# A change to a kernel

A Trainium2 kernel in raw Bass. Each change is traced through the code before it is run; then its result is given, and at the end why.

## The inputs

From the reference program:

~~~python
D_MODEL = 1024
BATCH = 1
SEQ = 1024
DEPTH = 1
DEC_BATCH = 8
DEC_SEQ = 16
PAST_LEN = 512
CHUNK = 64
Q_BLOCK = 128
EPS = 1e-6
D_FF = 2816
MLA_HEADS = 8
Q_LORA = 384
KV_LORA = 256
NOPE_DIM = 64
ROPE_DIM = 32
MLA_V_DIM = 64
ROPE_THETA = 10000.0
FOX_HEADS = 8
FOX_HEAD_DIM = 64
FOX_W = FOX_HEADS * FOX_HEAD_DIM
MIX_W = MLA_HEADS * MLA_V_DIM + FOX_W
IN_COLS = Q_LORA + KV_LORA + ROPE_DIM + 3 * FOX_W + FOX_HEADS
kernel_name = "mla_fox_macaron_streaming_step"
_drawn_inputs = setup_inputs
def setup_inputs(seed: int = 0) -> dict:
    key = jax.random.key(seed)
    ks = jax.random.split(key, 32)
    f32 = jnp.float32
    def nrm(k, shape, scale=1.0):
        return jax.random.normal(k, shape, f32) * scale
    def gain(k, n):
        return 1.0 + 0.02 * jax.random.normal(k, (DEPTH, n), f32)
    return {
        "x_prompt": nrm(ks[0], (BATCH, SEQ, D_MODEL)),
        "x_sample": nrm(ks[1], (DEC_BATCH, DEC_SEQ, D_MODEL)),
        "cache_mla_ckv": nrm(ks[2], (DEPTH, DEC_BATCH, PAST_LEN, KV_LORA)),
        "cache_mla_krope": nrm(ks[3], (DEPTH, DEC_BATCH, PAST_LEN, ROPE_DIM)),
        "cache_fox_k": nrm(ks[4], (DEPTH, DEC_BATCH, PAST_LEN, FOX_HEADS, FOX_HEAD_DIM)),
        "cache_fox_v": nrm(ks[5], (DEPTH, DEC_BATCH, PAST_LEN, FOX_HEADS, FOX_HEAD_DIM)),
        "cache_fox_logf": jax.nn.log_sigmoid(3.0 + nrm(ks[6], (DEPTH, DEC_BATCH, PAST_LEN, FOX_HEADS))),
        "g_ffn1_pre": gain(ks[7], D_MODEL),
        "g_ffn1_post": gain(ks[8], D_MODEL),
        "w_ffn1_gu": nrm(ks[9], (DEPTH, D_MODEL, 2 * D_FF), D_MODEL ** -0.5),
        "w_ffn1_down": nrm(ks[10], (DEPTH, D_FF, D_MODEL), D_FF ** -0.5),
        "g_mix_pre": gain(ks[11], D_MODEL),
        "g_mix_post": gain(ks[12], D_MODEL),
        "w_in": nrm(ks[13], (DEPTH, D_MODEL, IN_COLS), D_MODEL ** -0.5),
        "b_forget": 3.0 + 0.1 * nrm(ks[14], (DEPTH, FOX_HEADS)),
        "g_q_latent": gain(ks[15], Q_LORA),
        "w_q_up": nrm(ks[16], (DEPTH, Q_LORA, MLA_HEADS * (NOPE_DIM + ROPE_DIM)), Q_LORA ** -0.5),
        "g_kv_latent": gain(ks[17], KV_LORA),
        "w_kv_up": nrm(ks[18], (DEPTH, KV_LORA, MLA_HEADS * (NOPE_DIM + MLA_V_DIM)), KV_LORA ** -0.5),
        "w_out": nrm(ks[19], (DEPTH, MIX_W, D_MODEL), MIX_W ** -0.5),
        "g_ffn2_pre": gain(ks[20], D_MODEL),
        "g_ffn2_post": gain(ks[21], D_MODEL),
        "w_ffn2_gu": nrm(ks[22], (DEPTH, D_MODEL, 2 * D_FF), D_MODEL ** -0.5),
        "w_ffn2_down": nrm(ks[23], (DEPTH, D_FF, D_MODEL), D_FF ** -0.5),
    }
def setup_inputs(seed=0):
    import zlib
    import numpy as np
    out = dict(_drawn_inputs(seed))
    spreads = {}
    factors = {'g_ffn1_pre': 3.283,
     'g_ffn1_post': 4.945,
     'g_mix_post': 11.92,
     'g_q_latent': 8.0,
     'g_kv_latent': 3.02,
     'g_ffn2_pre': 21.505,
     'g_ffn2_post': 34.792,
     'cache_fox_logf': 4.089}
    for name, (base, spread) in spreads.items():
        noise = np.random.default_rng([zlib.crc32(name.encode()), seed]).standard_normal(out[name].shape)
        drawn = base * np.exp(spread * noise) if base else spread * noise
        out[name] = __import__('jax').numpy.asarray(drawn.astype(out[name].dtype))
    for name, factor in factors.items():
        out[name] = (out[name] * factor).astype(out[name].dtype)
    return out
~~~

## The kernel

This version passes the check below. Parts that the changes do not touch are left out, as marked.

~~~python
import numpy as np
import concourse.bass as bass
from concourse import mybir
from contextlib import ExitStack
F32, F32R, BF16 = mybir.dt.float32, mybir.dt.float32r, mybir.dt.bfloat16
ACT, ALU, AX = mybir.ActivationFunctionType, mybir.AluOpType, mybir.AxisListType
P = 128
D = 1024
KD = D // P
SEQ, DECB, DECT, PAST = 1024, 8, 16, 512
T = SEQ + DECB * DECT
TT = T // P
PT = SEQ // P
TG, GN = 3, T // 3
FF = 2816
FC = FF // P
FB = 2
NB = FC // FB
EPS = 1e-6
HALF = 512
# ... lines 21 to 29 left out
                def _(pool):
                    for s in self.sems:
                        pool.sem_clear(s)
        return self.ctx.__exit__(*e)
    def sb(self, name, shape, dt=F32):
        return self.ctx.enter_context(self.nc.sbuf_tensor(f"{self.tag}_{name}", shape, dt))
    def ps(self, name, shape, dt=F32):
        return self.ctx.enter_context(self.nc.psum_tensor(f"{self.tag}_{name}", shape, dt))
    def sem(self, name):
        self.sems.append(self.ctx.enter_context(self.nc.semaphore(f"{self.tag}_{name}")))
        return self.sems[-1]
    def block(self):
        return self.nc.Block()
def plain(ap):
    return ap.bitcast(F32)
# ... lines 45 to 47 left out
    return pe.matmul(out, w_lo, x_hi, start=False, stop=last)
class Region:
    def __init__(self, nc, tag, start, size):
        self.nc, self.tag, self.at, self.end = nc, tag, start, start + size
    def take(self, name, shape, dt=F32):
        size = int(np.prod(shape[1:])) * 4
        assert self.at + size <= self.end
        part = self.nc.alloc_sbuf_tensor_at(f"{self.tag}_{name}", shape, dt, offset=self.at)
        self.at += size
        return part
class Boundary:
    def __init__(self, k, name, acc, acc_ready, ident, xT_hi, xT_lo, post, pre, buffers, flips):
        self.acc, self.acc_ready, self.ident, self.xT_hi, self.xT_lo = acc, acc_ready, ident, xT_hi, xT_lo
        self.post, self.pre, self.flips = post, pre, flips
# ... lines 62 to 64 left out
        self.steps = TT + (self.lag + 2 if pre else 0)
# ... lines 66 to 73 left out
            [k.sem(f"{name}_{n}_{m}") for m in ("post", "pre")] for n in ("squared", "mean_ok", "root_ok", "rstd_ok", "normed")]
        self.by_dve = 0 if pre is not None else 2
        self.summed, self.stored, self.flipped, self.hi_ok, self.lo_ok = [k.sem(f"{name}_{n}") for n in ("summed", "stored", "flipped", "hi_ok", "lo_ok")]
# ... lines 77 to 85 left out
    def load_and_store(self, sp, end=TT, start=0):
# ... lines 87 to 160 left out
def feed_forward(nc, tag, ident, acc, xT_hi, xT_lo, w_gu, w_down, gu_raw, gu_in, rows_of, entry_pre, exit_post, exit_pre, load_next):
    with Tools(nc, tag) as k:
        starts = {}
        def buffer(name, shape, dt=F32):
# ... lines 165 to 170 left out
        gu_hi = [buffer(f"gu_hi{j}", [P, KD, 2 * P], F32R) for j in range(FB)]
        gu_lo = [buffer(f"gu_lo{j}", [P, KD, 2 * P], F32R) for j in range(FB)]
# ... lines 173 to 184 left out
        hi_ok = k.sem("hi_ok")
        W = FB + 1
        lo_ok = k.sem("lo_ok")
# ... lines 188 to 191 left out
        a_hi_ok = k.sem("a_hi_ok")
        a_lo_ok = k.sem("a_lo_ok")
# ... lines 194 to 199 stand in the diff
        def row_there(act, t):
            if rows_of:
# ... lines 202 to 204 left out
        entry = Boundary(k, "entry", acc, row_there, ident, xT_hi, xT_lo, None, entry_pre,
# ... lines 206 to 210 left out
        with k.block() as block:
            @block.sync
            def _(sp):
                def gate_up(i, ahead, j):
                    sp.wait_ge(lo_ok, i * W + (ahead * W + j + 1))
                    load_gate_up(sp, gu_raw[j], w_gu, bass.ds(i * FB + (ahead * FB + j), 1), gu_in[j])
# ... lines 217 to 236 left out
            def _(pool):
                def gate_up(i, ahead, j):
                    pool.wait_ge(hi_ok, i * W + (ahead * W + j + 1))
                    pool.tensor_tensor(gu_lo[j][:, :, :], gu_raw[j][:, :, :], plain(gu_hi[j][:, :, :]), ALU.subtract).then_inc(lo_ok, 1)
                def down(i):
# ... lines 242 to 248 stand in the diff
                    for j in range(FB):
                        gate_up(i, 1, j)
                down(LAST)
                for s in range(TT):
                    leave.pool(pool, s)
            @block.scalar
            def _(act):
                def gate_up(i, ahead, j):
                    act.wait_ge(gu_in[j], i * 32 + (ahead * 32 + 32))
                    act.wait_ge(gu_ready, i * GU + (ahead * GU + TG * (j + 1)))
                    act.activation(gu_hi[j][:, :, :], gu_raw[j][:, :, :], ACT.Copy).then_inc(hi_ok, 1)
                def units(i):
                    for j in range(FB):
                        for g in range(TG):
# ... lines 263 to 266 left out
                            act.activation(a_hi[:, j, g * GN:g * GN + GN], prod[:, u % 2, :], ACT.Copy).then_inc(a_hi_ok, 1)
                        if j == 0:
# ... lines 269 to 279 stand in the diff
                        gate_up(i, 1, j)
                units(LAST)
                for s in range(leave.steps):
                    leave.act(act, s)
            @block.vector
            def _(dve):
                def units(i):
                    for j in range(FB):
                        for g in range(TG):
# ... lines 289 to 292 left out
                            dve.tensor_tensor(a_lo[:, j, g * GN:g * GN + GN], prod[:, u % 2, :], plain(a_hi[:, j, g * GN:g * GN + GN]),
                                              ALU.subtract).then_inc(a_lo_ok, 1)
                def down(i, t, first=False):
                    for h in range(2):
                        m = 2 * t + h
                        dst = acc[:, t, h * HALF:h * HALF + HALF]
                        dve.wait_ge(down_ready, i * DU + (1 + m + 1))
                        if first:
                            dve.tensor_copy(dst, down_ps[:, m % DR, :]).then_inc(added, 1)
                        else:
# ... lines 303 to 310 stand in the diff
                with dve.Fori(1, LAST) as i:
                    units(i)
# ... lines 313 to 319 left out
                        leave.dve(dve, s - 1)
            @block.tensor
# ... lines 322 to 333 stand in the diff
                            last.then_inc(gu_ready, 1)
                        between(s)
                def down(i, t):
                    if t == 0:
                        pe.wait_ge(lo_ok, i * W + (W + W))
                    pe.wait_ge(a_lo_ok, i * GU + ((FB - 1) * TG + t * P // GN + 1))
# ... lines 340 to 373 left out
QL, KVL, ROPE, NOPE, VD = 384, 256, 32, 64, 64
H = 8
FW = H * 64
QW = NOPE + ROPE
# ... lines 378 to 380 left out
QC, KC = QL // P, KVL // P
KH = KD // 2
def load_in_group(sp, raw, w_in, columns, loaded):
    src = w_in.rearrange("(k p) n -> p k n", p=P)
    for h in range(2):
        at = 0
# ... lines 387 to 389 left out
def input_projection(nc, tag, w_in, raw, raw_at, first_in, xT_hi, xT_lo, fox_rows, cq, ckv, gate):
    cols = [[(FOX_AT + n * FW, FW)] for n in range(3)] + [[(0, QL), (GATE_AT, H)], [(QL, KVL + ROPE)]]
    width = [sum(w for _, w in c) for c in cols]
    NG = len(cols)
    R = 3
    with Tools(nc, tag) as k:
        stage = k.sb("stage", [P, R, HALF])
        k.sb("before_raw", [P, (raw_at - nc.sbuf_base) // 4])
        assert nc.sbuf_base == raw_at
        k.sb("raw_place", [P, 2 * KH * HALF])
# ... lines 400 to 402 left out
        w_at = [first_in] + [[k.sem(f"w_at{n}{h}") for h in range(2)] for n in range(1, NG)]
        hi_ok = k.sem("hi_ok")
        lo_ok = k.sem("lo_ok")
# ... lines 406 to 411 left out
            def _(sp):
                for n in range(NG):
                    if n + 1 < NG:
                        sp.wait_ge(lo_ok, KD * n + KD)
                        load_in_group(sp, raw, w_in, cols[n + 1], w_at[n + 1])
                    if n < 3:
                        for t in range(TT):
                            sp.wait_ge(taken, R + n * TT + t + 1)
                            sp.dma_start(fox_rows[n, t * P:t * P + P, :], stage[:, t % R, :]).then_inc(stored[t % R], 16)
                for s in range(R):
                    sp.wait_ge(stored[s], 3 * TT // R * 16)
            @block.scalar
            def _(act):
                for n in range(NG):
                    for c in range(KD):
                        h, kk = divmod(c, KH)
                        if kk == 0:
                            act.wait_ge(w_at[n][h], 16 * len(cols[n]))
                        if n:
                            act.wait_ge(piece_used, (n - 1) * (KD - 1) + c + 1) if c < KD - 1 else act.wait_ge(tile_ok, n * TT)
                        act.activation(hi[h][:, kk, 0:width[n]], raw[h][:, kk, 0:width[n]], ACT.Copy).then_inc(hi_ok, 1)
# ... lines 433 to 473 left out
def latents(nc, tag, ident, cq, ckv, gate, g_q, g_kv, b_forget, w_q_up, w_kv_up, cos_sin, q_rows, kv_rows, region, krope, logf, ckv_out, krope_out, logf_out):
    R = 3
# ... lines 476 to 489 left out
        flip = k.ps("flip", [P, 4, HALF])
        prod = k.ps("prod", [P, 4, HALF])
        w_at = [k.sem(f"w_at{n}") for n in range(2)]
        consts_in, w_hi, w_q_lo, w_kv_lo, squared, mean_ok, root_ok, rstd_ok, normed, flipped, hi_ok, lo_ok, made, taken, rotated, roped = [
            k.sem(n) for n in ("consts_in", "w_hi", "w_q_lo", "w_kv_lo", "squared", "mean_ok", "root_ok", "rstd_ok", "normed", "flipped", "hi_ok", "lo_ok",
                               "made", "taken", "rotated", "roped")]
# ... lines 496 to 503 left out
            def _(sp):
                sp.dma_start(gq_bc[:, :], g_q.partition_broadcast(P)).then_inc(consts_in, 16)
                sp.dma_start(gkv_bc[:, :], g_kv.partition_broadcast(P)).then_inc(consts_in, 16)
                sp.dma_start(bf_bc[:, :], b_forget.partition_broadcast(P)).then_inc(consts_in, 16)
                sp.dma_start(cs[:, :, :, :], cos_sin).then_inc(consts_in, 16)
                sp.dma_start(q_raw[:, :, :], w_q_up.rearrange("(k p) n -> p k n", p=P)).then_inc(w_at[0], 16)
                sp.dma_start(kv_raw[:, :, :], w_kv_up.rearrange("(k p) n -> p k n", p=P)).then_inc(w_at[1], 16)
                sp.wait_ge(key_roped, 2)
                sp.dma_start(krope_out.rearrange("(t p) n -> p t n", p=P), krope[:, :, :]).then_inc(stored, 16)
                sp.wait_ge(gated, 1)
                sp.dma_start(logf_out.rearrange("(t p) n -> p t n", p=P), logf[:, :, :]).then_inc(stored, 16)
                sp.wait_ge(normed, 2 * TT)
                sp.dma_start(ckv_out.rearrange("(t p) n -> p t n", p=P), ckv[:, :, 0:KVL]).then_inc(stored, 16)
                sp.wait_ge(stored, 48)
            @block.gpsimd
            def _(pool):
                pool.wait_ge(w_hi, 1)
                pool.tensor_tensor(q_lo[:, :, :], q_raw[:, :, :], plain(q_hi[:, :, :]), ALU.subtract).then_inc(w_q_lo, 1)
# ... lines 522 to 649 left out
KROWS = NM + PT
HALVES = SEQ // HALF
HT = HALF // P
# ... lines 653 to 656 left out
MAX_AT = {2: (0, 1), 3: (2, 3), 4: (4,), 5: (5,), 6: (6,), 7: (7,)}
ROWS_AT = {8: 0, 9: 1}
# ... lines 659 to 665 stand in the diff
        v_st = [k.sb(f"v_st{b}", [P, PT, VD + 1]) for b in range(2)]
        qT_hi = [k.sb(f"qT_hi{b}", [KROWS, SEQ], F32R) for b in range(2)]
        qT_lo = [k.sb(f"qT_lo{b}", [KROWS, SEQ], F32R) for b in range(2)]
# ... lines 669 to 675 left out
        scores = k.ps("scores", [P, 2, HALF])
# ... lines 677 to 690 left out
        pv_ok = k.sem("pv_ok")
# ... lines 692 to 694 left out
        def prep_parts(b, r):
            st, hi, lo = (q_st, qT_hi, qT_lo) if r % 2 == 0 else (k_st, kT_hi, kT_lo)
# ... lines 697 to 702 stand in the diff
                    pool.memset(nmax[b][:, :, :], 0.0).then_inc(cleared, 1)
                    pool.memset(v_st[b][:, :, VD:VD + 1], 1.0).then_inc(cleared, 1)
                if load_count:
                    pool.wait_ge(loaded, load_count * 16)
                with pool.Fori(0, PAIRS) as i:
                    for b in range(2):
                        pool.wait_ge(prepared, i * (2 * PREP) + (b + 1) * PREP)
                        stage_head(pool, i * 2 + b, q_st[b], k_st[b], staged)
                        pool.wait_ge(pv_ok, i * (2 * NCH) + (b + 1) * NCH)
                        pool.tensor_copy(v_st[b][:, :, 0:VD], v_of(i * 2 + b)).then_inc(v_staged, 1)
# ... lines 713 to 796 left out
            def _(pe):
# ... lines 798 to 867 left out
                with pe.Fori(0, PAIRS - 1) as i:
                    for b in range(2):
# ... lines 870 to 887 stand in the diff
        k_decay = k.sb("k_decay", [P, PT, H, 2])
        with Tools(nc, "cumsum") as c:
            within = c.ps("within", [P, PT, H])
# ... lines 891 to 894 left out
            before = c.sb("before", [P, PT, H])
# ... lines 896 to 898 left out
                def _(pe):
                    every = logf[:, 0:PT, :]
                    pe.matmul(within[:, :, :], tri, every, start=True, stop=True)
                    pe.matmul(totals[:, :, :], ones, every, start=True, stop=True).then_inc(summed, 1)
# ... lines 903 to 919 left out
        def stage(pool, n, q_st, k_st, done):
            pool.tensor_copy(q_st[:, :, 0:64], rows[0][:, :, bass.ds(n * 64, 64)]).then_inc(done, 1)
            pool.tensor_copy(q_st[:, :, 64:66].unsqueeze(2), q_decay[:, :, bass.ds(n, 1), :]).then_inc(done, 1)
            pool.memset(q_st[:, :, 66:68], 1 / scale).then_inc(done, 1)
            pool.tensor_copy(k_st[:, :, 0:64], rows[1][:, :, bass.ds(n * 64, 64)]).then_inc(done, 1)
            pool.memset(k_st[:, :, 64:66], 1.0).then_inc(done, 1)
# ... lines 926 to 964 stand in the diff
                pool.memset(s["qbd"][:, :, :, :], 0.0).then_inc(ready, 1)
                pool.memset(ones[:, :], 1.0).then_inc(ready, 1)
            @block.tensor
            def _(pe):
                pe.wait_ge(rows_in, 112)
                pe.wait_ge(regrouped, 1)
# ... lines 971 to 1005 left out
            def _(dve):
# ... lines 1007 to 1012 left out
                for j in range(2):
                    for c in range(4):
                        src = flip[64 * j:64 * j + 64, 1, c * P:c * P + P].rearrange("p (b t) -> p b t", t=NEW)
                        last = dve.tensor_scalar(s["qbd"][64 * j:64 * j + 64, c, :, (2 * c + j) * NEW:(2 * c + j + 1) * NEW], src, 64 ** -0.5, None, ALU.mult)
                last.then_inc(moved, 1)
                dve.wait_ge(flipped, 3)
                dve.tensor_copy(s["knT"][:, :, :], flip[:, 2, :].rearrange("p (c n) -> p c n", c=4)).then_inc(moved, 1)
                dve.wait_ge(flipped, 4)
                dve.tensor_copy(s["cnT"][:, :, :], flip[:, 3, 0:KVL].rearrange("p (c n) -> p c n", c=KC))
                dve.tensor_copy(s["krnT"][:, :], flip[0:ROPE, 3, KVL:KVL + P])
# ... lines 1023 to 1029 left out
                        dve.tensor_copy(s["qrT"][:, :, hs, :].rearrange("p b h t -> p h b t"), flip[0:ROPE, n % 4, :].rearrange("p (h b t) -> p h b t", h=4, t=NEW)).then_inc(moved, 1)
# ... lines 1031 to 1036 left out
                    dve.tensor_copy(s["qcT"][:, c, :, hs, :].rearrange("p b h t -> p h b t"), flip[:, n % 4, :].rearrange("p (h b t) -> p h b t", h=4, t=NEW)).then_inc(moved, 1)
                dve.wait_ge(ready, 2)
                dve.wait_ge(moved, 16)
                dve.tensor_tensor_scan(cum[:, :], ones[:, :], logs[:, :], 0.0, ALU.mult, ALU.add).then_inc(scanned, 1)
                dve.wait_ge(scanned, 1)
                dve.tensor_scalar(s["aug_r"][0:BH, :], cum[:, :], -1.0, None, ALU.mult)
                dve.memset(s["aug_r"][BH:P, :], 1.0)
                dve.tensor_copy(s["l_new"][BH:P, :], cum[:, PAST:KEYS]).then_inc(scanned, 1)
                dve.wait_ge(scanned, 2)
# ... lines 1046 to 1057 stand in the diff
        ckvT = k.sb("ckvT", [P, KC, PAST])
        krT = k.sb("krT", [ROPE, PAST])
        fkT = k.sb("fkT", [P, 4, PAST])
# ... lines 1061 to 1070 left out
        o_mla = k.sb("o_mla", [P, DECB, KVL])
        o_fox = k.sb("o_fox", [P, DECB, 64])
        flip = k.ps("flip", [P, 2, HALF])
        scores = k.ps("scores", [P, 3 * HALF])
# ... lines 1075 to 1078 left out
        span = [scores[:, mla_at:mla_at + KEYS], scores[:, fox_at:fox_at + KEYS]]
        cached_part = [span[0][:, 0:PAST], span[1][:, NEW:KEYS]]
        new_part = [span[0][:, PAST:KEYS], span[1][:, 0:NEW]]
# ... lines 1082 to 1088 stand in the diff
        flip_ready = k.sem("flip_ready")
        flip_ok = [k.sem("flip_ok_act"), k.sem("flip_ok_dve")]
        s_ready = k.sem("s_ready")
        raw_max, max_ok, exp_ok, pt_ready, pt_ok = [k.sem(n) for n in ("raw_max", "max_ok", "exp_ok", "pt_ready", "pt_ok")]
        pv_ok = k.sem("pv_ok")
        inverse_ok, picked_ok, folded_ok, mla_taken, fox_taken = [k.sem(n) for n in ("inverse_ok", "picked_ok", "folded_ok", "mla_taken", "fox_taken")]
        LOADS, STAGES, FLIPS = 3, 4, 7
# ... lines 1096 to 1099 left out
            return source[:, r, :] if what == "kr" else source[:, r, c * P:c * P + P]
        def flip_number(b, g):
            return b * FLIPS + g
# ... lines 1103 to 1122 stand in the diff
                    for b in range(2):
                        n = i * 2 + b
                        pool.wait_ge(s_ready, i * 4 + (2 * b + 2))
                        pool.tensor_copy(qc[b][:, :, :].unsqueeze(2), s["qcT"][:, :, bass.ds(n, 1), :, :].rearrange("p c b h t -> p c b (h t)")).then_inc(staged, 1)
                        pool.tensor_copy(qr[b][:, :].unsqueeze(1), s["qrT"][:, bass.ds(n, 1), :, :].rearrange("p b h t -> p b (h t)")).then_inc(staged, 1)
                        pool.tensor_copy(qf[b][:, :, :].unsqueeze(2), s["qbd"][:, :, bass.ds(n, 1), :]).then_inc(staged, 1)
                        pool.tensor_copy(qa[b][:, :].unsqueeze(1), s["aug_l"][:, bass.ds(n, 1), :]).then_inc(staged, 1)
# ... lines 1130 to 1136 left out
            def _(act):
# ... lines 1138 to 1143 left out
                def exponents(i2, b):
                    act.wait_ge(max_ok, i2 * 4 + (2 * b + 2))
                    for m in range(2):
                        act.activation(p_sb[m][:, :], span[m], ACT.Exp, bias=nmax[:, b, m:m + 1],
                                       scale=QW ** -0.5 if m == 0 else 1.0, accum_out=total[:, b, m:m + 1]).then_inc(exp_ok, 1)
# ... lines 1149 to 1205 left out
            def _(pe):
# ... lines 1207 to 1241 left out
                def stream(i, b, follows):
# ... lines 1243 to 1259 left out
                    for m in range(2):
# ... lines 1261 to 1263 left out
                        rows, new_rows, w = (ckv[b], cn[b], KVL) if m == 0 else (fv[b], vn[b], FW)
# ... lines 1265 to 1272 left out
                for b in range(2):
                    stream(DECB // 2 - 1, b, b == 0)
        with Tools(nc, "back") as e:
# ... lines 1276 to 1282 stand in the diff
                @block.sync
                def _(sp):
                    load_fox_rows(sp, fox_rows, prompt_rows, prompt_loaded)
# ... lines 1286 to 1298 stand in the diff
                        for c in range(KC):
                            pe.matmul(mla_out[:, h * VD:h * VD + VD], olT[:, c, h, :, :].rearrange("p b t -> p (b t)"), s["w_kv"][:, c, h * P + NOPE:h * P + P],
# ... lines 1301 to 1304 left out
                @block.vector
                def _(dve):
# ... lines 1307 to 1334 stand in the diff
        leave = Boundary(k, "exit", acc, row_made, ident, xT_hi, xT_lo, post, pre,
                         [Region(nc, tag, at, 2 * D * 4) for at in (more_at, more_at + 2 * D * 4, raw_at, raw_at + 2 * D * 4)],
                         [leave_flip[:, n, :] for n in range(4)])
        def split_weight(eng, c):
            eng.wait_ge(w_hi, c + 1)
            eng.tensor_tensor(lo[:, c, :], raw[:, c % RAW, :], plain(hi[:, c, :]), ALU.subtract).then_inc(w_lo[c % 2], 1)
# ... lines 1341 to 1350 stand in the diff
                load_next(sp)
                leave.load_and_store(sp, TT, TT - 2)
            @block.scalar
            def _(act):
                def split_high(t):
                    for h in range(2):
                        act.wait_ge(flipped, 2 * t + h + 1)
# ... lines 1358 to 1369 left out
            def _(pool):
                for c in range(0, KD, 2):
                    split_weight(pool, c)
                for t in range(TT):
                    leave.pool(pool, t)
# ... lines 1375 to 1420 left out
def layer(nc, x_prompt, x_sample, cache_ckv, cache_krope, cache_fk, cache_fv, cache_logf, g1_pre, g1_post, w1_gu, w1_down,
          gm_pre, gm_post, w_in, b_forget, g_q, w_q_up, g_kv, w_kv_up, w_out, g2_pre, g2_post, w2_gu, w2_down,
          identity, masks, triangle, pick, select, cos_sin, y, ckv_out, krope_out, fox_rows, logf_out):
    h1 = nc.dram_tensor("h1", [T, D], F32, kind="Internal").ap()
    h2 = nc.dram_tensor("h2", [T, D], F32, kind="Internal").ap()
    def x_rows(t):
        return x_prompt[t * P:t * P + P, :] if t < PT else x_sample
    def tile_of(a):
        return lambda t: a[t * P:t * P + P, :]
    with Tools(nc, "all") as k:
        ident = k.sb("ident", [P, P])
        ident_bf = k.sb("ident_bf", [P, P], BF16)
        mask_bf = k.sb("mask_bf", [P, 2 * P + NEW], BF16)
        tri, ones, head_pick = k.sb("tri", [P, P]), k.sb("ones", [P, P]), k.sb("head_pick", [P, H])
# ... lines 1435 to 1439 left out
                def _(sp):
                    sp.dma_start(ident[:, :], identity).then_inc(consts_in, 16)
                    sp.dma_start(wide[:, :], masks).then_inc(consts_in, 16)
                    sp.dma_start(tri[:, :], triangle).then_inc(consts_in, 16)
                    sp.dma_start(head_pick[:, :], pick).then_inc(consts_in, 16)
                @block.vector
                def _(dve):
                    dve.wait_ge(consts_in, 64)
                    dve.memset(ones[:, :], 1.0)
                    dve.tensor_copy(ident_bf[:, :], ident[:, :])
                    dve.tensor_copy(mask_bf[:, :], wide[:, :])
        acc = k.sb("acc", [P, TT, D])
        xT_at = nc.sbuf_base
        xT_hi, xT_lo = k.sb("xT_hi", [P, KD, T], F32R), k.sb("xT_lo", [P, KD, T], F32R)
        after_xT = nc.sbuf_base
        piece = KD * 2 * P * 4
# ... lines 1456 to 1461 stand in the diff
            load_in_group(sp, in_raw, w_in, [(FOX_AT, FW)], in_at)
        def load_w2(sp):
            for j in range(FB):
                load_gate_up(sp, gu_raw[j], w2_gu, bass.ds(j, 1), gu_in[1][j])
        def spare(tag):
            return Region(nc, tag, xT_at, 2 * KD * T * 4)
        feed_forward(nc, "ffn1", ident, acc, xT_hi, xT_lo, w1_gu, w1_down, gu_raw, gu_in[0], x_rows, g1_pre,
                     (g1_post, 0.5, x_rows, tile_of(h1)), gm_pre, load_w_in)
        with Tools(nc, "mix") as m:
            fox_loaded = m.sem("fox_loaded")
            logf, krope = m.sb("logf", [P, TT, H]), m.sb("krope", [P, TT, ROPE])
            with Tools(nc, "lat") as l:
                cq, ckv, gate = l.sb("cq", [P, TT, QL]), l.sb("ckv", [P, TT, KVL + ROPE]), l.sb("gate", [P, TT, H])
                input_projection(nc, "inp", w_in, in_raw, in_raw_at, in_at, xT_hi, xT_lo, fox_rows, cq, ckv, gate)
                up = spare("up_rows")
# ... lines 1477 to 1499 stand in the diff
    import numpy as _np
    import concourse.bacc as _bacc
# ... lines 1502 to 1504 left out
    shapes = dict(
# ... lines 1506 to 1508 left out
        w_out=(D, D), g_ffn2_pre=(D,), g_ffn2_post=(D,), w_ffn2_gu=(D, 2 * FF), w_ffn2_down=(FF, D))
# ... lines 1510 to 1516 left out
    select = _np.zeros((BH, DECB, P), f32)
# ... lines 1518 to 1532 left out
    y, ckv, krope, fox, logf = (r[f"out_{n}"] for n in outs)
    results = [y[:SEQ].reshape(1, SEQ, D), y[SEQ:].reshape(DECB, DECT, D)]
    for rows, lead in ((slice(0, SEQ), (1, 1, SEQ)), (slice(SEQ, T), (1, DECB, DECT))):
# ... lines 1536 to 1538 left out
~~~

## The check

Each version is built for the chip and then run in the instruction-level simulator with its race detector on. The run must end, and the outputs must be finite and agree with the reference within bounds. A version can fail by a data race, a semaphore race, a deadlock, NaN or inf, wrong values, a read of memory that it has not written, or a refusal by the build. The simulator fills memory that was never written with NaN and refuses most reads of bytes that still belong to an earlier tile. The race detector takes semaphore waits and drains, with what follows from them, as order. Queue order serves between TensorE's matmuls and transposes, except in the row-tile case below; on another engine it does not order a compute instruction's write after an earlier compute instruction's read, whatever the distance. It also counts as data races, when nothing orders them, two engines on one PSUM bank and 32-partition quadrant, reads included; two matmuls from different row tiles of one tiling mode into one bank and quadrant; and two Pool instructions in which different Q7 cores both read or both write the same 16 partitions, the cores being counted from each operand's start partition. A wait on an engine's compute instruction covers its earlier compute instructions. Most reads of SBUF or PSUM bytes last written under another tensor's name are refused, padding included.

## Change 1, to the kernel above

~~~diff
--- before.py
+++ after.py
@@ -194,6 +194,7 @@
         DU = TT * 2
         down_ready = k.sem("down_ready")
         added = k.sem("added")
+        bit_hi, bit_lo = k.sem("bit_hi"), k.sem("bit_lo")
         row_in = [k.sem(f"row_in{t}") for t in range(TT if rows_of else 0)]
         dn_src = w_down.rearrange("(f p) n -> p f n", p=P)
         LAST = NB - 1
@@ -242,7 +243,8 @@
                     pool.wait_ge(hi_ok, i * W + W)
                     pool.tensor_tensor(dn_lo[:, :, :], dn_raw[:, :, :], plain(dn_hi[:, :, :]), ALU.subtract).then_inc(lo_ok, 1)
                 pool.sem_inc(lo_ok, W)
-                for j in range(FB):
+                pool.wait_ge(lo_ok, W + 1)
+                for j in range(1, FB):
                     gate_up(0, 0, j)
                 with pool.Fori(0, LAST) as i:
                     down(i)
@@ -269,11 +271,15 @@
                             act.wait_ge(dn_in, i * 16 + 16)
                             act.wait_ge(down_ready, i * DU + 1)
                             act.activation(dn_hi[:, :, :], dn_raw[:, :, :], ACT.Copy).then_inc(hi_ok, 1)
-                for s in range(entry.steps if entry else FB):
+                for s in range(entry.steps if entry else 7):
                     if entry:
                         entry.act(act, s)
-                    if s in ((2, 6) if entry else (0, 1)):
-                        gate_up(0, 0, int(s not in (0, 2)))
+                    if s == 2:
+                        act.wait_ge(gu_in[0], 32)
+                        for kk in range(KD):
+                            act.activation(gu_hi[0][:, kk, :], gu_raw[0][:, kk, :], ACT.Copy).then_inc(bit_hi if kk < KD - 1 else hi_ok, 1)
+                    if s == 6:
+                        gate_up(0, 0, 1)
                 with act.Fori(0, LAST) as i:
                     units(i)
                     for j in range(FB):
@@ -303,8 +309,13 @@
                             dve.tensor_tensor(dst, down_ps[:, m % DR, :], dst, ALU.add).then_inc(added, 1)
                 dve.sem_inc(prod_ok, 2)
                 dve.sem_inc(added, DR)
-                for s in range(entry.steps if entry else 0):
-                    entry.dve(dve, s)
+                for s in range(entry.steps if entry else 4):
+                    if entry:
+                        entry.dve(dve, s)
+                    if s == 3:
+                        for kk in range(KD):
+                            dve.wait_ge(bit_hi, kk + 1) if kk < KD - 1 else dve.wait_ge(hi_ok, 1)
+                            dve.tensor_tensor(gu_lo[0][:, kk, :], gu_raw[0][:, kk, :], plain(gu_hi[0][:, kk, :]), ALU.subtract).then_inc(bit_lo if kk < KD - 1 else lo_ok, 1)
                 units(0)
                 for t in range(TT):
                     down(0, t, True)
@@ -322,12 +333,15 @@
             def _(pe):
                 def gate_up(i, j, g, between=lambda s: None):
                     u = j * TG + g
-                    if g == 0:
+                    bits = isinstance(i, int) and (i, j, g) == (0, 0, 0)
+                    if g == 0 and not bits:
                         pe.wait_ge(lo_ok, i * W + (W + j + 1))
                     pe.wait_ge(prod_ok, i * GU + (u + 1))
                     toks = slice(g * GN, g * GN + GN)
                     for s, bank in enumerate((gate_ps, up_ps)):
                         for kk in range(KD):
+                            if bits and s == 0:
+                                pe.wait_ge(bit_lo, kk + 1) if kk < KD - 1 else pe.wait_ge(lo_ok, W + 1)
                             last = split_product(pe, bank[:, u % 2, 0:GN], gu_hi[j][:, kk, s * P:s * P + P], gu_lo[j][:, kk, s * P:s * P + P],
                                                  xT_hi[:, kk, toks], xT_lo[:, kk, toks], kk == 0, kk == KD - 1)
                         if s == 1:
@@ -659,7 +673,7 @@
 PREP = 4
 PASS = PREP // 2 + 1
 assert NCH % 2 == 0 and KROWS <= P and HALVES == 2
-def prompt_attention(nc, tag, ident, ident_bf, mask_bf, kdim, scale, loaded, load_count, stage_head, stage_ops, v_of, o_rows, o_at):
+def prompt_attention(nc, tag, ident, ident_bf, mask_bf, kdim, scale, loaded, load_count, stage_head, stage_ops, v_of, o_rows, o_at, load_next):
     with Tools(nc, tag) as k:
         q_st = [k.sb(f"q_st{b}", [P, PT, kdim]) for b in range(2)]
         k_st = [k.sb(f"k_st{b}", [P, PT, kdim]) for b in range(2)]
@@ -697,6 +711,9 @@
             cols = slice(r // 2 * HALF, r // 2 * HALF + HALF)
             return st[b], hi[b][0:kdim, cols], lo[b][0:kdim, cols]
         with k.block() as block:
+            @block.sync
+            def _(sp):
+                load_next(sp)
             @block.gpsimd
             def _(pool):
                 for b in range(2):
@@ -870,18 +887,18 @@
                         head(i * 2 + b, b, True)
                 for b in range(2):
                     head(H - 2 + b, b, b == 0)
-def mla_prompt(nc, ident, ident_bf, mask_bf, q_rows, kv_rows, krope, o_rows):
+def mla_prompt(nc, ident, ident_bf, mask_bf, q_rows, kv_rows, krope, o_rows, load_next):
     def stage(pool, n, q_st, k_st, done):
         pool.tensor_copy(q_st[:, :, :], q_rows[:, 0:PT, bass.ds(n * QW, QW)]).then_inc(done, 1)
         pool.tensor_copy(k_st[:, :, 0:NOPE], kv_rows[:, :, bass.ds(n * (NOPE + VD), NOPE)]).then_inc(done, 1)
         pool.tensor_copy(k_st[:, :, NOPE:QW], krope[:, 0:PT, :]).then_inc(done, 1)
     def v_of(n):
         return kv_rows[:, :, bass.ds(n * (NOPE + VD) + NOPE, VD)]
-    prompt_attention(nc, "mla", ident, ident_bf, mask_bf, QW, QW ** -0.5, None, 0, stage, 3, v_of, o_rows, 0)
+    prompt_attention(nc, "mla", ident, ident_bf, mask_bf, QW, QW ** -0.5, None, 0, stage, 3, v_of, o_rows, 0, load_next)
 def load_fox_rows(sp, fox_rows, rows, loaded):
     for n in range(3):
         sp.dma_start(rows[n][:, :, :], fox_rows[n, 0:SEQ, :].rearrange("(t p) n -> p t n", p=P)).then_inc(loaded, 16)
-def fox_prompt(nc, ident, ident_bf, mask_bf, tri, ones, logf, rows, loaded, o_rows):
+def fox_prompt(nc, ident, ident_bf, mask_bf, tri, ones, logf, rows, loaded, o_rows, load_next):
     scale = 64 ** -0.5
     with Tools(nc, "decay") as k:
         q_decay = k.sb("q_decay", [P, PT, H, 2])
@@ -926,39 +943,42 @@
             pool.tensor_copy(k_st[:, :, 66:68].unsqueeze(2), k_decay[:, :, bass.ds(n, 1), :]).then_inc(done, 1)
         def v_of(n):
             return rows[2][:, :, bass.ds(n * VD, VD)]
-        prompt_attention(nc, "fox", ident, ident_bf, mask_bf, 68, scale, loaded, 3, stage, 6, v_of, o_rows, H * VD)
+        prompt_attention(nc, "fox", ident, ident_bf, mask_bf, 68, scale, loaded, 3, stage, 6, v_of, o_rows, H * VD, load_next)
 NEW = DECT
 CK = PAST // P
 KEYS = PAST + NEW
 BH = DECB * H
 assert BH == 64 and H * NEW == P and PAST % 64 == 0 and NEW <= 64
-def sample_setup(nc, ident, q_sample, w_kv_up, select, cache_logf, fox_rows, ckv_out, krope_out, logf_out, s):
+def load_setup_rows(sp, cache_logf, fox_rows, ckv_out, krope_out, w_kv_up, logf_out, s, rows_in):
+    tail = slice(SEQ, T)
+    for dst, src in ((s["logs_in"][:, :, :, :], cache_logf.rearrange("b (p r) h -> p b r h", r=CK)), (s["fq"][:, :], fox_rows[0, tail, :]),
+                     (s["fk"][:, :], fox_rows[1, tail, :]), (s["cn"][:, :], ckv_out[tail, :]), (s["kn"][:, :], krope_out[tail, :]),
+                     (s["w_kv"][:, :, :], w_kv_up.rearrange("(k p) n -> p k n", p=P)),
+                     (s["new_logs"][:, :, :], logf_out[tail, :].rearrange("(b t) h -> t b h", t=NEW))):
+        sp.dma_start(dst, src).then_inc(rows_in, 16)
+def load_keys(sp, at, kr, fk, cache_krope, cache_fk, loaded):
+    for dst, src in ((kr, cache_krope), (fk, cache_fk)):
+        sp.dma_start(dst[:, :, :], cache_rows(src, at)).then_inc(loaded, 16)
+def cache_rows(src, at):
+    return src[at, :, :].rearrange("b (p r) n -> p (b r) n", r=CK)
+def sample_setup(nc, ident, q_sample, select, rows_in, load_first_keys, s):
     with Tools(nc, "setup") as k:
-        logs_in = k.sb("logs_in", [P, DECB, CK, H])
         logs_r = k.sb("logs_r", [P, CK, DECB, H])
-        new_logs = k.sb("new_logs", [NEW, DECB, H])
         logs = k.sb("logs", [BH, KEYS])
         ones = k.sb("ones", [BH, KEYS])
         cum = k.sb("cum", [BH, KEYS])
-        fq, fk, cn, kn = k.sb("fq", [P, FW]), k.sb("fk", [P, FW]), k.sb("cn", [P, KVL]), k.sb("kn", [P, ROPE])
+        logs_in, new_logs, fq, fk, cn, kn = [s[n] for n in ("logs_in", "new_logs", "fq", "fk", "cn", "kn")]
         qnT = k.sb("qnT", [NOPE, H, P])
         wkT = k.sb("wkT", [NOPE, H, KVL])
         flip = k.ps("flip", [P, 4, HALF])
-        rows_in, regrouped, sel_at, flipped, moved, ready, scanned, absorbed = [k.sem(n) for n in ("rows_in", "regrouped", "sel_at", "flipped", "moved", "ready", "scanned", "absorbed")]
+        regrouped, sel_at, flipped, moved, ready, scanned = [k.sem(n) for n in ("regrouped", "sel_at", "flipped", "moved", "ready", "scanned")]
         sel_low, sel_high = s["aug_l"][0:BH, :, :], s["aug_l"][BH:P, :, :]
         with k.block() as block:
             @block.sync
             def _(sp):
-                sp.dma_start(logs_in[:, :, :, :], cache_logf.rearrange("b (p r) h -> p b r h", r=CK)).then_inc(rows_in, 16)
-                tail = slice(SEQ, T)
-                sp.dma_start(fq[:, :], fox_rows[0, tail, :]).then_inc(rows_in, 16)
-                sp.dma_start(fk[:, :], fox_rows[1, tail, :]).then_inc(rows_in, 16)
-                sp.dma_start(cn[:, :], ckv_out[tail, :]).then_inc(rows_in, 16)
-                sp.dma_start(kn[:, :], krope_out[tail, :]).then_inc(rows_in, 16)
-                sp.dma_start(s["w_kv"][:, :, :], w_kv_up.rearrange("(k p) n -> p k n", p=P)).then_inc(rows_in, 16)
-                sp.dma_start(new_logs[:, :, :], logf_out[tail, :].rearrange("(b t) h -> t b h", t=NEW)).then_inc(rows_in, 16)
                 sp.dma_start(sel_low, select).then_inc(sel_at, 16)
                 sp.dma_start(sel_high, select).then_inc(sel_at, 16)
+                load_first_keys(sp)
                 sp.wait_ge(sel_at, 32)
             @block.gpsimd
             def _(pool):
@@ -1046,12 +1066,10 @@
                 dve.wait_ge(sel_at, 32)
                 grid = sel_high.rearrange("q b (h t) -> q (b h) t", t=NEW)
                 dve.tensor_tensor(grid, grid, s["l_new"][BH:P, :].unsqueeze(1).broadcast_to([BH, BH, NEW]), ALU.mult)
-def sample_attention(nc, ident, ident_bf, mask_bf, head_pick, s, cache_ckv, cache_krope, cache_fk, cache_fv, fox_rows, ckv_out, o_rows, prompt_rows, prompt_loaded):
+def sample_attention(nc, ident, ident_bf, mask_bf, head_pick, s, cache_ckv, cache_krope, cache_fk, cache_fv, fox_rows, ckv_out, o_rows, prompt_rows, prompt_loaded, keys_in):
     with Tools(nc, "dec") as k:
-        ckv_in = [k.sb(f"ckv_in{b}", [P, CK, KVL]) for b in range(2)]
+        ckv_in, kr, fk = [[s[f"{n}{b}"] for b in range(2)] for n in ("ckv_in", "kr", "fk")]
         ckv = [k.sb(f"ckv{b}", [P, CK, KVL]) for b in range(2)]
-        kr = [k.sb(f"kr{b}", [P, CK, ROPE]) for b in range(2)]
-        fk = [k.sb(f"fk{b}", [P, CK, FW]) for b in range(2)]
         fv = [s["fv0"], s["fv1"]]
         cn = [k.sb(f"cn{b}", [NEW, KVL]) for b in range(2)]
         vn = [k.sb(f"vn{b}", [NEW, FW]) for b in range(2)]
@@ -1082,7 +1100,6 @@
         p_cached = [p_sb[0][:, 0:PAST], p_sb[1][:, NEW:KEYS]]
         p_new = [p_sb[0][:, PAST:KEYS], p_sb[1][:, 0:NEW]]
         pTn_ps = [scores[0:NEW, HALF + (m + 1) * P:HALF + (m + 2) * P] for m in range(2)]
-        keys_in = [k.sem(f"keys_in{b}") for b in range(2)]
         values_in = [k.sem(f"values_in{b}") for b in range(2)]
         staged = k.sem("staged")
         kept = k.sem("kept")
@@ -1103,20 +1120,21 @@
         with k.block() as block:
             @block.sync
             def _(sp):
-                with sp.Fori(0, DECB // 2) as i:
+                def values(i, b):
+                    sp.wait_ge(pv_ok, i * 4 + (2 * b + 2))
+                    sp.dma_start(fv[b][:, :, :], cache_rows(cache_fv, bass.ds(i * 2 + b, 1))).then_inc(values_in[b], 16)
+                    new = bass.ds(i * (2 * NEW) + (b * NEW + SEQ), NEW)
+                    sp.dma_start(cn[b][:, :], ckv_out[new, :]).then_inc(values_in[b], 16)
+                    sp.dma_start(vn[b][:, :], fox_rows[2, new, :]).then_inc(values_in[b], 16)
+                with sp.Fori(0, DECB // 2 - 1) as i:
                     for b in range(2):
-                        def cache_of(src):
-                            return src[bass.ds(i * 2 + b, 1), :, :].rearrange("b (p r) n -> p (b r) n", r=CK)
-                        sp.wait_ge(flip_ready, i * (2 * FLIPS) + (b + 1) * FLIPS)
-                        sp.dma_start(kr[b][:, :, :], cache_of(cache_krope)).then_inc(keys_in[b], 16)
-                        sp.dma_start(fk[b][:, :, :], cache_of(cache_fk)).then_inc(keys_in[b], 16)
-                        sp.wait_ge(kept, i * 2 + (b + 1))
-                        sp.dma_start(ckv_in[b][:, :, :], cache_of(cache_ckv)).then_inc(keys_in[b], 16)
-                        sp.wait_ge(pv_ok, i * 4 + (2 * b + 2))
-                        sp.dma_start(fv[b][:, :, :], cache_of(cache_fv)).then_inc(values_in[b], 16)
-                        new = bass.ds((i * 2 + b) * NEW + SEQ, NEW)
-                        sp.dma_start(cn[b][:, :], ckv_out[new, :]).then_inc(values_in[b], 16)
-                        sp.dma_start(vn[b][:, :], fox_rows[2, new, :]).then_inc(values_in[b], 16)
+                        values(i, b)
+                        sp.wait_ge(flip_ready, i * (2 * FLIPS) + (2 * FLIPS + (b + 1) * FLIPS))
+                        load_keys(sp, bass.ds(i * 2 + (b + 2), 1), kr[b], fk[b], cache_krope, cache_fk, keys_in[b])
+                        sp.wait_ge(kept, i * 2 + (b + 3))
+                        sp.dma_start(ckv_in[b][:, :, :], cache_rows(cache_ckv, bass.ds(i * 2 + (b + 2), 1))).then_inc(keys_in[b], 16)
+                for b in range(2):
+                    values(DECB // 2 - 1, b)
             @block.gpsimd
             def _(pool):
                 with pool.Fori(0, DECB // 2) as i:
@@ -1276,7 +1294,7 @@
             olT = fk[0][:, :, :].rearrange("p r n -> p (r n)").rearrange("p (c h b t) -> p c h b t", c=KC, h=H, t=NEW)
             ofT = fk[1][0:64, :, :].rearrange("p r n -> p (r n)")[:, 0:H * P].rearrange("p (h b t) -> p h b t", h=H, t=NEW)
             hop, hopped, rows_ok = e.sem("hop"), e.sem("hopped"), e.sem("rows_ok")
-            banks = [flip[:, 0, :], flip[:, 1, :]]
+            banks = [flip[:, 0, :], flip[:, 1, :], scores[:, 0:HALF], scores[:, HALF:2 * HALF]]
             mla_out, fox_out = pT_ps[:, 0, :], o_ps[:, :]
             units = [(b, m) for b in range(DECB) for m in range(2)]
             with e.block() as block:
@@ -1286,13 +1304,13 @@
                 @block.tensor
                 def _(pe):
                     for n, (b, m) in enumerate(units):
-                        if n >= 2:
-                            pe.wait_ge(hopped, n - 1)
+                        if n >= 4:
+                            pe.wait_ge(hopped, n - 3)
                         if m == 0:
                             for c in range(KC):
-                                last = pe.transpose(banks[m][:, c * P:c * P + P], o_mla[:, b, c * P:c * P + P], ident[:, :])
+                                last = pe.transpose(banks[n % 4][:, c * P:c * P + P], o_mla[:, b, c * P:c * P + P], ident[:, :])
                         else:
-                            last = pe.transpose(banks[m][0:64, 0:P], o_fox[:, b, :], ident[:, :])
+                            last = pe.transpose(banks[n % 4][0:64, 0:P], o_fox[:, b, :], ident[:, :])
                         last.then_inc(hop, 1)
                     pe.wait_ge(hopped, len(units))
                     for h in range(H):
@@ -1307,28 +1325,28 @@
                     for n, (b, m) in enumerate(units):
                         dve.wait_ge(hop, n + 1)
                         if m == 0:
-                            dve.tensor_copy(olT[:, :, :, b, :], banks[m][:, 0:KVL].rearrange("p (c h t) -> p c h t", c=KC, t=NEW)).then_inc(hopped, 1)
+                            dve.tensor_copy(olT[:, :, :, b, :], banks[n % 4][:, 0:KVL].rearrange("p (c h t) -> p c h t", c=KC, t=NEW)).then_inc(hopped, 1)
                         else:
-                            dve.tensor_copy(ofT[:, :, b, :], banks[m][0:64, 0:P].rearrange("p (h t) -> p h t", t=NEW)).then_inc(hopped, 1)
+                            dve.tensor_copy(ofT[:, :, b, :], banks[n % 4][0:64, 0:P].rearrange("p (h t) -> p h t", t=NEW)).then_inc(hopped, 1)
                     dve.wait_ge(hop, len(units) + 1)
                     dve.tensor_copy(o_rows[:, PT, 0:HALF], mla_out)
                     dve.tensor_copy(o_rows[:, PT, HALF:D], fox_out)
-def output_projection(nc, tag, ident, w_out, xT_hi, xT_lo, acc, post, pre, load_next):
-    RAW = 4
+RAW = 4
+def load_w_out(sp, w_out, raw, c, w_at):
+    sp.dma_start(raw[:, c % RAW, :], w_out.rearrange("(k p) n -> p k n", p=P)[:, c, :]).then_inc(w_at[c % RAW], 16)
+def output_projection(nc, tag, ident, w_out, raw, raw_at, w_at, xT_hi, xT_lo, acc, post, pre, load_next):
     with Tools(nc, tag) as k:
         hi = k.sb("hi", [P, KD, D], F32R)
         lo = k.sb("lo", [P, KD, D], F32R)
-        raw_at = nc.sbuf_base
-        raw = k.sb("raw", [P, RAW, D])
+        assert nc.sbuf_base == raw_at
+        k.sb("raw_place", [P, RAW, D])
         more_at = nc.sbuf_base
         k.sb("more", [P, 4, D])
         prod = k.ps("prod", [P, 2, HALF])
         flip = k.ps("flip", [P, 2, HALF])
         leave_flip = k.ps("leave_flip", [P, 4, HALF])
-        w_at = [k.sem(f"w_at{s}") for s in range(RAW)]
         w_lo = [k.sem(f"w_lo_{n}") for n in ("pool", "dve")]
         w_hi, flipped, hi_ok, lo_ok, made, taken = [k.sem(n) for n in ("w_hi", "flipped", "hi_ok", "lo_ok", "made", "taken")]
-        src = w_out.rearrange("(k p) n -> p k n", p=P)
         AFTER = 3
         def row_made(act, t):
             act.wait_ge(taken, 2 * t + 2)
@@ -1341,10 +1359,9 @@
         with k.block() as block:
             @block.sync
             def _(sp):
-                for c in range(KD):
-                    if c >= RAW:
-                        sp.wait_ge(w_lo[c % 2], (c - RAW) // 2 + 1)
-                    sp.dma_start(raw[:, c % RAW, :], src[:, c, :]).then_inc(w_at[c % RAW], 16)
+                for c in range(RAW, KD):
+                    sp.wait_ge(w_lo[c % 2], (c - RAW) // 2 + 1)
+                    load_w_out(sp, w_out, raw, c, w_at)
                 leave.load_first(sp)
                 leave.load_and_store(sp, TT - 2)
                 sp.wait_ge(made, 2 * TT)
@@ -1456,6 +1473,9 @@
         gu_raw = [nc.alloc_sbuf_tensor_at(f"gu_raw{j}", [P, KD, 2 * P], F32, offset=after_xT + j * piece) for j in range(FB)]
         in_raw_at = after_xT + 2 * FB * piece
         in_raw = [nc.alloc_sbuf_tensor_at(f"in_raw{h}", [P, KH, HALF], F32, offset=in_raw_at + h * KH * HALF * 4) for h in range(2)]
+        w_out_raw_at = after_xT + 2 * KD * D * 4
+        w_out_raw = nc.alloc_sbuf_tensor_at("w_out_raw", [P, RAW, D], F32, offset=w_out_raw_at)
+        w_out_at = [k.sem(f"w_out_at{n}") for n in range(RAW)]
         gu_in = [[k.sem(f"gu_in{n}{j}") for j in range(FB)] for n in range(2)]
         in_at = [k.sem(f"in_at{h}") for h in range(2)]
         def load_w_in(sp):
@@ -1477,23 +1497,39 @@
                 kv_rows, q_rows = up.take("kv_rows", [P, PT, D]), up.take("q_rows", [P, TT, H * QW])
                 latents(nc, "latents", ident, cq, ckv, gate, g_q, g_kv, b_forget, w_q_up, w_kv_up, cos_sin, q_rows, kv_rows, up,
                         krope, logf, ckv_out, krope_out, logf_out)
-            mla_prompt(nc, ident, ident_bf, mask_bf[:, 0:P], q_rows, kv_rows, krope, acc)
+            own = {}
+            places = (
+                (Region(nc, "dec_tail", xT_at + KD * T * 8 - KC * D * 4, KC * D * 4), dict(w_kv=[P, KC, D])),
+                (Region(nc, "dec_past", xT_at + (PT * D + TT * H * QW) * 4, KD * T * 8 - (PT * D + TT * H * QW + KC * D) * 4),
+                 dict(logs_in=[P, DECB, CK, H], new_logs=[NEW, DECB, H], cn=[P, KVL], kn=[P, ROPE], fq=[P, FW])),
+                (Region(nc, "dec_high", nc.sbuf_usable_end // 32 * 32 - 2 * CK * (KVL + ROPE + FW) * 4 - FW * 4, 2 * CK * (KVL + ROPE + FW) * 4 + FW * 4),
+                 dict(fk=[P, FW], **{f"{n}{b}": [P, CK, w] for b in range(2) for n, w in (("ckv_in", KVL), ("kr", ROPE), ("fk", FW))})),
+                (Region(nc, "dec_x", xT_at, (PT * D + TT * H * QW) * 4), dict(
+                    qbd=[P, 4, DECB, P], qcT=[P, KC, DECB, H, NEW], aug_l=[P, DECB, P], knT=[P, 4, P], cnT=[P, KC, P], krnT=[ROPE, P],
+                    qrT=[ROPE, DECB, H, NEW], aug_r=[P, KEYS], l_new=[P, NEW], fv0=[P, CK, FW], fv1=[P, CK, FW])))
+            for region, parts in places:
+                own |= {name: region.take(name, shape) for name, shape in parts.items()}
+            setup_in = m.sem("setup_in")
+            keys_in = [m.sem(f"keys_in{b}") for b in range(2)]
+            def load_first_keys(sp):
+                for b in range(2):
+                    load_keys(sp, bass.ds(b, 1), own[f"kr{b}"], own[f"fk{b}"], cache_krope, cache_fk, keys_in[b])
+                    sp.dma_start(own[f"ckv_in{b}"][:, :, :], cache_rows(cache_ckv, bass.ds(b, 1))).then_inc(keys_in[b], 16)
+            mla_prompt(nc, ident, ident_bf, mask_bf[:, 0:P], q_rows, kv_rows, krope, acc,
+                       lambda sp: load_setup_rows(sp, cache_logf, fox_rows, ckv_out, krope_out, w_kv_up, logf_out, own, setup_in))
             with Tools(nc, "dec_all") as d:
                 q_sample = d.sb("q_sample", [P, H * QW])
                 with d.block() as block:
                     @block.vector
                     def _(dve):
                         dve.tensor_copy(q_sample[:, :], q_rows[:, PT, :])
-                free = spare("dec_x")
-                s = {name: free.take(name, shape) for name, shape in dict(
-                    w_kv=[P, KC, D], qbd=[P, 4, DECB, P], qcT=[P, KC, DECB, H, NEW], aug_l=[P, DECB, P], knT=[P, 4, P], cnT=[P, KC, P], krnT=[ROPE, P],
-                    qrT=[ROPE, DECB, H, NEW], aug_r=[P, KEYS], l_new=[P, NEW], fv0=[P, CK, FW], fv1=[P, CK, FW]).items()}
-                past_w = Region(nc, "fox_x", xT_at + KC * D * 4, 3 * PT * FW * 4)
-                fox_prompt_rows = [past_w.take(f"rows{n}", [P, PT, FW]) for n in range(3)]
-                sample_setup(nc, ident, q_sample, w_kv_up, select, cache_logf, fox_rows, ckv_out, krope_out, logf_out, s)
-                sample_attention(nc, ident, ident_bf, mask_bf[:, 2 * P:2 * P + NEW], head_pick[:, :], s, cache_ckv, cache_krope, cache_fk, cache_fv, fox_rows, ckv_out, acc, fox_prompt_rows, fox_loaded)
-            fox_prompt(nc, ident, ident_bf, mask_bf[:, P:2 * P], tri[:, :], ones[:, :], logf, fox_prompt_rows, fox_loaded, acc)
-        output_projection(nc, "outp", ident, w_out, xT_hi, xT_lo, acc, (gm_post, 1.0, tile_of(h1), tile_of(h2)), g2_pre, load_w2)
+                fox_x = Region(nc, "fox_x", xT_at, 3 * PT * FW * 4)
+                fox_prompt_rows = [fox_x.take(f"rows{n}", [P, PT, FW]) for n in range(3)]
+                sample_setup(nc, ident, q_sample, select, setup_in, load_first_keys, own)
+                sample_attention(nc, ident, ident_bf, mask_bf[:, 2 * P:2 * P + NEW], head_pick[:, :], own, cache_ckv, cache_krope, cache_fk, cache_fv, fox_rows, ckv_out, acc, fox_prompt_rows, fox_loaded, keys_in)
+            fox_prompt(nc, ident, ident_bf, mask_bf[:, P:2 * P], tri[:, :], ones[:, :], logf, fox_prompt_rows, fox_loaded, acc,
+                       lambda sp: [load_w_out(sp, w_out, w_out_raw, c, w_out_at) for c in range(RAW)])
+        output_projection(nc, "outp", ident, w_out, w_out_raw, w_out_raw_at, w_out_at, xT_hi, xT_lo, acc, (gm_post, 1.0, tile_of(h1), tile_of(h2)), g2_pre, load_w2)
         feed_forward(nc, "ffn2", ident, acc, xT_hi, xT_lo, w2_gu, w2_down, gu_raw, gu_in[1], None, None,
                      (g2_post, 0.5, tile_of(h2), tile_of(y)), None, lambda sp: None)
 def kernel(**inputs):
~~~

### Trace

1. Hunks in order.
   - `feed_forward`: new semaphores `bit_hi`, `bit_lo`. Pool's first job drops j=0 and gains a wait on `lo_ok`. ACT splits the first `gu_hi[0]` into 8 pieces at s==2. DVE makes `gu_lo[0]` in 8 pieces at s==3. TensorE waits per piece.
   - `prompt_attention`: a new SP block calling `load_next`, passed through `mla_prompt` and `fox_prompt`.
   - `load_setup_rows`, `load_keys`, `cache_rows` are split out. `sample_setup` takes its tensors from `s`; `absorbed` and the local `rows_in` go.
   - `sample_attention`: `ckv_in`, `kr`, `fk`, `keys_in` come from outside; the SP loop is shifted by two batches.
   - "back": four PSUM banks instead of two.
   - `output_projection`: `raw` and `w_at` come from outside, with the first 4 chunks loaded earlier.
   - `layer`: new `Region` placement.

2. `lo_ok` arithmetic, W = 3. Pool: `sem_inc(lo_ok, W)` gives 3. DVE's eighth piece adds 1, giving 4. Pool's `wait_ge(lo_ok, W + 1)` needs exactly both, since its own next increment follows that wait. Pool j=1 waits for `hi_ok` 2 and gives 5; `down(0)` waits for `hi_ok` 3 and gives 6. Could another increment meet a wait for 4? Seed 3 plus DVE 1 is the only set available before Pool passes. A wait for 3 cannot be met without the seed, as DVE has only 1 to give. So those counts carry one meaning each.

3. `hi_ok` and `bit_hi`. ACT pieces 0..6 raise `bit_hi` to 7 and piece 7 raises `hi_ok` to 1. DVE waits kk+1 for 0..6, then `hi_ok` 1. TensorE waits `bit_lo` 1..7, then `lo_ok` 4, before each s==0 product; at s==1 and g=1,2 all is already waited for. DVE's wait on ACT makes `gu_hi` pieces ordered for TensorE too. With `i` a loop value, `isinstance` is false and the old wait remains.

4. Does the dropped `gu_ready` wait matter? It guarded reuse of `gu_hi[0]`, and at the first fill nothing of this phase has read it. SP's reload of `gu_raw[0]` at i=0 waits `0*3 + (3+0+1)` = 4, which covers DVE's last read, and ACT's reads precede through `hi_ok`.

5. Deadlock between ACT and DVE at entry? ACT's pieces at s==2 wait only for `gu_in[0]` 32, a DMA. DVE at s==3 waits for these. ACT's later steps may wait for DVE, but the pieces come earlier in ACT's queue, so no cycle forms. With no entry, ACT's range 7 reaches s = 2 and 6, and DVE's range 4 reaches s = 3. An overlay of entry buffers on `gu_lo[0]` would stand in left-out lines; formerly Pool could write it right after ACT's s==2, and now the write comes after DVE's step 3, so no earlier than that.

6. Operand legality: DVE subtracts two SBUF tensors at partition 0 into an F32R slice, the form `a_lo` already has. Both inputs start in one quadrant, so the VectorE hang in the Trainium skill's "VectorE: DVE Perf Modes" has no A instruction here.

7. Regions in xT, whose size is 2*8*1152*4 = 73728. `kv_rows` is 32768 and `q_rows` 9*768*4 = 27648, ending at 60416. `dec_tail` is 65536..73728 and `w_kv` takes 8192. `dec_past` is 60416..65536, 5120 bytes: 1024+256+1024+128+2048 = 4480. The DMAs during `mla_prompt` therefore miss `q_rows` and `kv_rows`. Latents' other takes from `up` end with its block.

8. `dec_x` is 60416: 16384+8192+4096+2048+1024+512+4096+2112+64+8192+8192 = 54912, which fits. It is first written in `sample_setup`, after `q_sample` has been copied and that block left.

9. `dec_high`: 2*4*800*4 = 25600, plus 2048 = 27648, matching its parts. It starts near 212992-27648 = 185344 if the usable end is 208 KiB. The stack base: constants 2368, `acc` 36864, xT 73728 give 112960; `logf` and `krope` 1440 give 114400. During mla: `q_st`, `k_st` 12288, `v_st` 4160, and q and k transposed pairs 32768 reach 163616 if the k pair matches the q pair. About 21 KiB remain for the left-out tensors. The deciding lines 669 to 675 are not printed.

10. `w_out_raw` starts at 112960+65536 = 178496. During fox: 115424 with both decays, then 8704+4160+32768 gives 161056. About 17 KiB remain for the same left-out tensors. An overlap would be a data race with the new SP loads, but nothing printed shows one.

11. Dec stack: 114400+3072, then `ckv` 8192, `cn` 2048, `vn` 4096, transposed keys 14336, outputs 10240, staged queries about 8192, probabilities about 9 KiB, `picked` and `folded` 2304: near 176000, below `dec_high`. Setup's own tensors are near 20 KiB, also clear.

12. DRAM sources in `load_setup_rows`: `ckv_out`, `krope_out`, `logf_out` have been waited for by `stored` 48; `fox_rows` by `stored[s]` in the projection. Seven DMAs give `setup_in` 112, and TensorE waits `rows_in` 112 before reading.

13. Was `absorbed` used? Printed lines never use it; left-out lines 971 to 1005, 1007 to 1012, 1023 to 1029 and 1031 to 1036 cannot be checked. A use there would be a NameError; nothing printed shows it.

14. SP in dec. The old wait for keys was `i*14 + (b+1)*7`; with batch n+2, i becomes i+1, giving `i*14 + 14 + (b+1)*7`. Old `kept` `i*2+b+1` becomes `i*2+b+3`. Trips 0..2 load batches 2..7, and batches 0 and 1 come in setup. Values: trips 0..2 plus the tail at 3, with `pv_ok` unchanged. `keys_in[b]` gets 48 per batch as before, 192 in all.

15. Cycle through the new order? `values(i,1)` sits behind flips and keeps of batch 2i, which need keys of 2i (loaded one trip earlier) and `pv` of 2i-2. Neither needs values of 2i+1. At the last trip `values(3,0)` waits `pv_ok` 14. It closes.

16. "back": unit 4 reuses bank 0 after `hopped` 1, and unit 15 reuses bank 3 after `hopped` 12, i.e. unit 11 copied. `scores` has 3 banks, two used; the products go to `pT_ps` and `o_ps`. `olT` needs 2048 elements and `fk0` has 4*512. SP writes fox rows at 0..49152, while TensorE reads `w_kv` at 65536: disjoint.

17. `output_projection`: `hi` and `lo` are 65536 from `after_xT`, so the assertion on `raw_at` holds. Chunks 4..7 wait `w_lo` 1,1,2,2 as before; the order on each `w_at` is kept, c then c+4. `raw` is written and read under one name, `w_out_raw`. The earlier load starts after "back" has finished with `fk0`.

18. Weighing: no printed line shows a fault. The riskiest access is the load of `w_out_raw` at 178496 (and `fk` at 185344) beneath attention tensors whose sizes are partly unseen; the printed sum of 161056 leaves it clear. The removed `absorbed` comes second. The forecast is a pass.

Verdict before the run: it passes the check (chance of passing: 72 in 100).

### Result

The version passed the check.

## Why change 1 passed

A near version failed with a semaphore race:

~~~text
SemaphoreRace: Pool (I-10547) increments semaphore 116:ffn2_lo_ok from 4 to 5 and is not ordered after SP (I-12679)'s wait for it >= 4, which can be met by DVE (I-10770) (incremented it to 4) and also by this update: on hardware the wait may pass after either.
~~~

From that version to this one:

~~~diff
--- before.py
+++ after.py
@@ -244,4 +244,5 @@
                     pool.tensor_tensor(dn_lo[:, :, :], dn_raw[:, :, :], plain(dn_hi[:, :, :]), ALU.subtract).then_inc(lo_ok, 1)
                 pool.sem_inc(lo_ok, W)
+                pool.wait_ge(lo_ok, W + 1)
                 for j in range(1, FB):
                     gate_up(0, 0, j)
~~~

The fragile place is `lo_ok`, which Pool and DVE now both raise. Pool's `pool.sem_inc(lo_ok, W)` gives 3, and DVE's last piece of `gu_lo[0]` adds 1. SP waits for `i * W + (ahead * W + j + 1)`, which is 4 on its first reload, before overwriting `gu_raw[0]`. TensorE waits for `W + 1`, also 4, before its last piece.

Without the added line, Pool runs `gate_up(0, 0, 1)` once `hi_ok` reaches 2. In `ffn2`, which has no entry, those are ACT's increments and say nothing about DVE. Pool can then take `lo_ok` from 3 to 4 while DVE still reads `gu_raw[0]`. The near version's message says exactly this: SP's wait for 4 "can be met by DVE" and also by Pool's update.

`pool.wait_ge(lo_ok, W + 1)` comes before Pool's next increment. Value 4 therefore needs Pool's 3 and DVE's 1, and Pool only goes to 5 afterwards. The deciding rule behind the message: an increment that a wait does not count, and that could stand in for one that it counts, must be ordered after that wait or after the increments that it counts. The counts come from the code. What a chip would do without the line was not run, but by those counts SP could overwrite bytes still being read.

The trace in hindsight. The forecast was right. Step 2 decided it: it gives 3 plus 1 equal to 4 and places Pool's increment to 5 after its wait, the order that the near version lacks. Step 5's "no earlier than that" rests on left-out lines: DVE's first piece needs `bit_hi` 1 and DVE's own step 3, whereas Pool used to wait for the full `hi_ok`. Steps 9 to 11 rest on unseen tensors and an assumed usable end, and step 13 on unseen uses of `absorbed`. The pass settles that the build met no missing name and the checker no overlap.

To carry over. When one engine takes over a share of increments on a semaphore that another engine also raises, check that the other engine's next increment is ordered after that share or after the wait on the shared count; if it is ordered after neither and can stand in for that share, the waiter can pass early.
